# A change to a kernel

A Trainium2 kernel in raw Bass for eight cores. Each change is traced through the code before it is run; then its result is given, and at the end why.

## The inputs

From the reference program:

~~~python
D_MODEL = 2048
BATCH = 1
SEQ = 8192
DEPTH = 2
MEM_LEN = 256
HEAD_DIM = 128
N_MIX_HEADS = D_MODEL // HEAD_DIM
MEM_HEADS = 4
MEM_W = MEM_HEADS * HEAD_DIM
ATTN_GROUPS = ((128, 1), (512, 4), (2048, 16))
ATTN_HEADS = N_MIX_HEADS - MEM_HEADS
HEADS_PER_GROUP = ATTN_HEADS // len(ATTN_GROUPS)
ATTN_W = ATTN_HEADS * HEAD_DIM
ATTN_OUT_W = HEADS_PER_GROUP * HEAD_DIM
BLK = 128
SGU_GROUPS = ATTN_HEADS
SGU_GROUP_DIM = HEAD_DIM
SGU_W = SGU_GROUPS * SGU_GROUP_DIM
SGU_CHUNK = 128
ROT_DIM = HEAD_DIM // 4
ROPE_THETA = 500000.0
FFN_HIDDEN = ((8 * D_MODEL // 3 + 255) // 256) * 256
NORM_EPS = 1e-6
LN_EPS = 1e-5
NEG_INF = -1e30
kernel_name = 'hybrid_dilated_attn_gmlp_memory_trunk'
def setup_inputs(seed: int = 0) -> dict:
    key = jax.random.key(seed)
    ks = jax.random.split(key, 24)
    n_a = (DEPTH + 1) // 2
    n_b = DEPTH // 2
    def dense(k, shape, fan_in):
        return jax.random.normal(k, shape, jnp.float32) * (fan_in ** -0.5)
    def gain(k, shape):
        return 1.0 + 0.02 * jax.random.normal(k, shape, jnp.float32)
    def small(k, shape):
        return 0.02 * jax.random.normal(k, shape, jnp.float32)
    x = jax.random.normal(ks[0], (BATCH, SEQ, D_MODEL), jnp.float32)
    mem = jax.random.normal(ks[1], (BATCH, MEM_LEN, D_MODEL), jnp.float32)
    offset = jax.random.randint(ks[2], (BATCH, 1), 0, 4096, dtype=jnp.int32)
    positions = offset + jnp.arange(SEQ, dtype=jnp.int32)[None, :]
    return {
        'x': x,
        'mem': mem,
        'positions': positions,
        'mix_norm': gain(ks[3], (DEPTH, D_MODEL)),
        'mem_norm': gain(ks[4], (DEPTH, D_MODEL)),
        'w_mem_kv': dense(ks[5], (DEPTH, D_MODEL, 2 * MEM_W), D_MODEL),
        'ffn_norm': gain(ks[6], (DEPTH, D_MODEL)),
        'w_gate': dense(ks[7], (DEPTH, D_MODEL, FFN_HIDDEN), D_MODEL),
        'w_up': dense(ks[8], (DEPTH, D_MODEL, FFN_HIDDEN), D_MODEL),
        'w_down': dense(ks[9], (DEPTH, FFN_HIDDEN, D_MODEL), FFN_HIDDEN),
        'attn_w_in': dense(ks[10], (n_a, D_MODEL, 3 * ATTN_W + MEM_W), D_MODEL),
        'attn_w_out': dense(ks[11], (n_a, ATTN_OUT_W + MEM_W, D_MODEL), ATTN_OUT_W + MEM_W),
        'sgu_w_in': dense(ks[12], (n_b, D_MODEL, 2 * SGU_W + MEM_W), D_MODEL),
        'sgu_ln_g': gain(ks[13], (n_b, SGU_W)),
        'sgu_ln_b': small(ks[14], (n_b, SGU_W)),
        'sgu_w_spatial': dense(ks[15], (n_b, SGU_GROUPS, SGU_CHUNK, SGU_CHUNK), SGU_CHUNK),
        'sgu_b_spatial': gain(ks[16], (n_b, SGU_GROUPS, SGU_CHUNK)),
        'sgu_w_out': dense(ks[17], (n_b, SGU_W + MEM_W, D_MODEL), SGU_W + MEM_W),
        'final_norm': gain(ks[18], (D_MODEL,)),
    }
~~~

## The kernel

This version passes the check below. Parts that the changes do not touch are left out, as marked.

~~~python
import heapq
import numpy as np
import concourse.bass as bass
import concourse.mybir as mybir
from contextlib import ExitStack
from concourse.bass_utils import run_bass_kernel_spmd
F32 = mybir.dt.float32
BF16 = mybir.dt.bfloat16
F16 = mybir.dt.float16
I32 = mybir.dt.int32
AF = mybir.ActivationFunctionType
ALU = mybir.AluOpType
NCORES = 8
TOK = 1024
DM = 2048
# ... lines 16 to 19 left out
KB = 1024
# ... lines 21 to 23 left out
class Op:
    __slots__ = ("eng", "ins", "wr", "dur", "deps", "raw", "prio", "slot", "cnt", "pos", "start",
                 "end", "cons", "after", "follow", "nd", "lat", "tbl", "waits", "sig", "clk", "ready", "land")
class Prog:
# ... lines 28 to 80 left out
        o.after = list(after)
# ... lines 82 to 160 left out
    def sync(self):
        know = {e: {} for e in ENGS}
        for o in self.glob:
# ... lines 164 to 166 left out
            for d, raw in o.deps.items():
# ... lines 168 to 179 left out
            for key, (val, d) in need.items():
                implied = False
                for key2, (val2, d2) in need.items():
                    if key2 != key and d2.clk.get(key, 0) >= val:
# ... lines 184 to 239 left out
class Buf:
    def __init__(self, nc, name, off, nbytes, dt, parts=128, arena=None):
        self.off, self.nbytes = off, nbytes
        self.es = 2 if dt in (BF16, F16) else 4
# ... lines 244 to 253 left out
    def r(self, lo=0, hi=None):
        hi = self.n if hi is None else hi
        return ("S", self.off + lo * self.es, self.off + hi * self.es)
    def r3(self, nb, stride, lo, hi):
        return [("S", self.off + (b * stride + lo) * self.es, self.off + (b * stride + hi) * self.es) for b in range(nb)]
XB = [("g3", 0, 512), ("g3", 1, 512), ("g3", 2, 512), ("g3", 3, 512), ("g2", 0, 512), ("g1", 0, 128),
      ("own", 0, 512), ("own", 1, 512)]
XOFF = np.concatenate([[0], np.cumsum([16 * b[2] for b in XB])]).tolist()
W0_V = {2: (0, 1), 1: (4, 5), 0: (8, 9)}
W0_K = {2: (2, 3), 1: (6, 7), 0: (10, 11)}
W0_QM = (12, 13)
# ... lines 265 to 271 stand in the diff
BPLACE = [[(185, 7, 121, 0, 136, 17, 128), (114, 178, 185, 168, 121, 18, 136), (128, 10, 112, 0, 175, 18, 120),
           (144, 189, 128, 152, 112, 18, 175), (120, 0, 145, 11, 183, 129, 190), (113, 152, 122, 169, 129, 145, 183)],
          [(185, 9, 120, 0, 136, 17, 129), (178, 154, 185, 143, 17, 119, 136), (9, 0, 40, 126, 150, 184, 176),
           (134, 158, 10, 168, 40, 184, 150), (127, 3, 120, 176, 135, 10, 35), (154, 192, 127, 113, 120, 0, 10)]]
UPLACE = [[[(32, 39), (25, 199.46875), (161, 143), (192, 149)], [(40, 26), (32, 183), (136, 198.71875), (167, 160)],
           [(26, 18), (41, 33), (136, 199.46875), (176, 159)]],
# ... lines 278 to 280 left out
def build():
    nc = bass.Bass("TRN2", target_bir_lowering=False)
    P = Prog(nc)
    def din(name, shape, dt=F32):
        return nc.dram_tensor(name, list(shape), dt, kind="ExternalInput").ap()
    xo = din("xo", [TOK, DM])
# ... lines 287 to 293 left out
    gfin_d = din("gfin", [128, DM])
    w0 = din("w0", [26, 128, 4096])
    wo0 = din("wo0", [4, 128, 4096])
    wkv = din("wkv", [8, 128, 4096])
    w1 = din("w1", [14, 128, 4096])
    wo1 = din("wo1", [8, 128, 4096])
    wgu = din("wgu", [88, 128, 4096])
    wd = din("wd", [2, 128, NFF * DM])
    lngb_d = din("lngb", [128, 24])
    bsp_d = din("bsp", [128, 1536])
    wst_d = din("wst", [128, 1536])
# ... lines 305 to 311 stand in the diff
        return Buf(nc, name, off, nbytes, dt, arena=arena)
    arenas = [(nc.alloc_sbuf_tensor_at(f"units{i}", [128, n], F16, offset=BASE + lo), lo)
              for i, (lo, n) in enumerate(((0, 24 * KB), (112 * KB, 46 * KB + 384)))]
    def unit_arena(off):
        return arenas[off >= 112 * KB]
    xs = sb("xs", 48 * KB, 64 * KB, F32)
# ... lines 318 to 321 left out
    tabs = {b: sb(f"tab{b}", o_ * KB, 4 * KB, F32) for b, o_ in ((0, 136), (1, 140), (2, 144), (3, 148), (4, 192), (6, 54), (7, 58))}
# ... lines 323 to 333 left out
    hTq = sb("hTq", 0, 32 * KB, F16)
    Sq = [sb(f"Sq{i}", (128 + 8 * i) * KB, 8 * KB, F16) for i in range(3)]
    fring = [sb(f"fr{i}", o_ * KB, 8 * KB, F16) for i, o_ in enumerate((112, 184, 120, 192))]
    fT = [sb(f"ft{i}", o_ * KB, 8 * KB, F16) for i, o_ in enumerate((152, 160))]
    fst = [sb(f"fs{i}", 40 * KB + 4096 * i, 4096, F16) for i in range(2)]
    snap = [sb(f"snap{i}", 168 * KB + 2048 * i, 2048, F32) for i in range(6)]
    upb = [sb(f"upb{i}", 180 * KB + 1024 * i, 1024, F16) for i in range(4)]
    sgb = [sb(f"sgb{i}", 200 * KB + 1024 * i, 1024, F16) for i in range(3)]
    gfin = sb("gfin", 134 * KB, 8 * KB, F32)
    G1 = sb("G1", 152 * KB, 32 * KB, F16)
    memT1p = sb("memT1p", 160 * KB, 8 * KB, F16)
# ... lines 345 to 353 stand in the diff
    wsT = sb("wsT", 200 * KB, 3 * KB, F16)
    onesh = sb("onesh", 188 * KB, 256, F16)
    tV = [sb(f"tV{i}", o_ * KB, 4 * KB, F16) for i, o_ in enumerate((200, 184, 188))]
    tU = sb("tU", 40 * KB, 8 * KB, F16)
    snv = sb("snv", 152 * KB, 32 * KB, F32)
    snapU = [sb(f"snu{i}", (192 + 2 * i) * KB, 2 * KB, F32) for i in range(4)]
    ut = [sb(f"ut{i}", o_ * KB, KB, F16) for i, o_ in enumerate((203, 38, 39))]
    memKTs = [sb("memKT0", 180 * KB, 2048), sb("memKT1", 184 * KB, 2048, F16)]
    memVs = [sb("memV0", 182 * KB, 2048), sb("memV1", 186 * KB, 2048)]
    pts = [[sb(f"pt{l}_{i}", o_ * KB + 1024 * i, 1024) for i in range(3 - l)] for l, o_ in enumerate((192, 188))]
    rdm = sb("rdm", 190 * KB, 2048, F32)
    pm = [sb(f"pm{i}", 195 * KB + 1024 * i, 1024) for i in range(2)]
    xnA = [sb(f"xnA{i}", 192 * KB + 4096 * i, 4096, F16) for i in range(2)]
    xnB = [sb("xnB0", 44 * KB, 4096, F16), sb("xnB1", 40 * KB, 4096, F16)]
# ... lines 368 to 383 left out
    idh = sb("idh", o, 256, F16)
# ... lines 385 to 389 left out
    def bankb(b):
        return psall[:, b, :].bitcast(F16)
# ... lines 392 to 403 left out
    def kreg(k):
        return ("K", k)
# ... lines 406 to 415 left out
    def dve(f, rd, wr, n, acc=1, **kw):
        return P.op("dve", f, rd, wr, dvet(n, acc), **kw)
    def spdma(f, rd, wr, slot, mb, **kw):
        return P.op("sp", f, rd, wr, mb / 0.33, slot=slot, **kw)
    def pooldma(f, rd, wr, slot, mb, **kw):
        return P.op("pool", f, rd, wr, mb / 0.33, slot=slot, **kw)
    class Ring:
        order = (96, 104, 112, 120)
        n = 0
        bufs = {}
        gen = {}
        def load(self, src, half=False, at=None, parts=1):
# ... lines 428 to 430 left out
            key = (at, half)
            if key not in self.bufs:
                self.bufs[key] = sb(f"ring{at}_{int(half)}", at * KB, 8 * KB, F16 if half else BF16)
            self.gen[at] = self.gen.get(at, 0) + 1
            rb = self.bufs[key]
            if parts == 1:
                pooldma(lambda g: g.dma_start(out=rb.ap, in_=src), [], [rb.r()], f"w{at}", 2.1)
                return rb
            n = rb.n // parts
            return rb, [(lambda i=i: pooldma(lambda g: g.dma_start(out=rb[i * n:(i + 1) * n], in_=src[:, i * n:(i + 1) * n]), [],
# ... lines 441 to 451 left out
    def interleave(a, b):
        na, nb = len(a), len(b)
        j = 0
        for i, f in enumerate(a):
            f()
            while j < nb and (j + 1) * na <= (i + 1) * nb:
                b[j]()
                j += 1
        while j < nb:
            b[j]()
            j += 1
    dve(lambda v: v.memset(eps_ap, EPS), [], [kreg("eps")], 1)
    dve(lambda v: v.memset(ones, 1.0), [], [ON_R], 128)
    dve(lambda v: v.memset(wsrc.ap, 1.0), [], [wsrc.r()], 512)
    act(lambda a: a.activation(out=small[254:255], in_=eps_ap, func=AF.Sin), [kreg("eps")], [kreg("warm")], 1, tbl="sin")
    spdma(lambda q: q.dma_start(out=gT.ap, in_=gT_d), [], [gT.r()], "c1", 0.1)
    spdma(lambda q: q.dma_start(out=invf, in_=invf_d), [], [kreg("invf")], "c3", 0.1)
# ... lines 469 to 492 left out
        for lo, src, sc, rg in ((0, tcm, 1.0, []), (n, tang, invf[qs, 1:2], [kreg("invf")])):
# ... lines 494 to 555 left out
        def front(after=()):
# ... lines 557 to 570 left out
            def f():
                lo = k * step + base
                dst = sg[lo:lo + n]
                f_ = lambda v: v.scalar_tensor_tensor(out=dst, in0=dst, scalar=gT[g0 + k:g0 + k + 1], in1=rb[0:n], op0=ALU.mult, op1=ALU.mult)
                if own is None:
                    dve(f_, [sg.r(lo, lo + n), rb.r(0, n), gT.r()], [sg.r(lo, lo + n)], n)
                else:
                    dve(f_, [sg.r(lo, lo + n), rb.r(0, n), gT.r()], [sg.r(lo, lo + n)], n)
# ... lines 579 to 655 left out
            def f():
                b = nextbank(P0B)
                for k0 in range(0, 16, 2):
                    v_mm(b, tt, k0)
                v_out(b, tt)
# ... lines 661 to 671 left out
            def f():
                w = weights(("k", gi, u // 2), w0[W0_K[gi][u // 2]])
                b = nextbank(P0B)
                c0 = (u % 2) * 128
                for hf in range(2):
                    pe([(lambda t, k=k: t.matmul(bank(b)[:, 0:n], w[k * 256 + c0:k * 256 + c0 + 128], hb[k * n:(k + 1) * n],
                                                 start=(k == 0), stop=(k == 15))) for k in range(hf * 8, hf * 8 + 8)],
                       [w.r(), hb.r(hf * 8 * n, (hf + 1) * 8 * n)], [PB(b)], n)
                def tile(hd):
                    lo = hd * HALO + TILE0[bi] * 128
                    return KTh[lo:lo + n], [KTh.r(lo, lo + n)]
                if u == 0:
                    put.append(rotary(b, bi, 128))
                    return
                copy_rows(b, n, None, *tile(u - 1), 0, 1)
                copy_rows(b, n, 0, *tile(3), u, 1)
                put[0](u - 1, *tile(u - 1), 1)
                if u == 3:
                    put[0](3, *tile(3), 1)
# ... lines 691 to 701 left out
    def own_v(gi):
        units = []
        def unit(j):
            def f():
                ws = [weights(("v", gi, h), w0[W0_V[gi][h]]) for h in range(2)]
                b = nextbank(P0B)
                for hf in range(2):
                    pe([(lambda t, k=k, hf=hf: t.matmul(
                        bank(b), own_tile(hT[k * TOK:(k + 1) * TOK], gi, j), ws[hf][(k % 8) * 512:(k % 8 + 1) * 512],
                        start=(hf == 0 and k == 0), stop=(hf == 1 and k == 15))) for k in range(hf * 8, hf * 8 + 8)],
                       [ws[hf].r(), hT.r(hf * 8 * TOK, (hf + 1) * 8 * TOK)], [PB(b)], 512)
                lo = (gi * 8 + j) * 512
                act(lambda a: a.copy(out=Vo[lo:lo + 512], in_=bank(b)), [PB(b)], [Vo.r(lo, lo + 512)], 512)
            return f
        return [unit(j) for j in range(8)]
    def mem_units(layer, mT, KT, VT):
        units = []
        def kunit(m):
            def f():
                w = weights(("mk", layer, m // 2), wkv[layer * 4 + m // 2])
                b = nextbank(P0B)
                c0 = (m % 2) * 128
                pe([(lambda t, k=k: t.matmul(bank(b)[:, 0:256], w[k * 256 + c0:k * 256 + c0 + 128], mT[k * 256:(k + 1) * 256],
                                             start=(k == 0), stop=(k == 15))) for k in range(16)],
                   [w.r(), mT.r(0, 4096)], [PB(b)], 256)
                act(lambda a: a.copy(out=KT[m * 256:(m + 1) * 256], in_=bank(b)[:, 0:256]), [PB(b)],
                    [KT.r(m * 256, (m + 1) * 256)], 256)
            return f
        def vunit(mt):
            def f():
                ws = [weights(("mv", layer, h), wkv[layer * 4 + 2 + h]) for h in range(2)]
                b = nextbank(P0B)
                for hf in range(2):
                    pe([(lambda t, k=k, hf=hf: t.matmul(bank(b), mT[(hf * 8 + k) * 256 + mt * 128:(hf * 8 + k) * 256 + mt * 128 + 128],
                                                 ws[hf][k * 512:(k + 1) * 512], start=(hf == 0 and k == 0), stop=(hf == 1 and k == 7)))
                        for k in range(8)], [ws[hf].r(), mT.r(0, 4096)], [PB(b)], 512)
                act(lambda a: a.copy(out=VT[mt * 512:(mt + 1) * 512], in_=bank(b)), [PB(b)],
                    [VT.r(mt * 512, (mt + 1) * 512)], 512)
            return f
        return [kunit(m) for m in range(4)] + [vunit(mt) for mt in range(2)]
    def qk_units(s):
# ... lines 743 to 745 left out
        def unit(x, u, th):
            def f():
                pc, c = divmod(x * 3 + u, 2)
                w = weights(("qk", s, pc), w0[W0_S + s * 3 + pc])
                b = nextbank(OB)
                proj(b, 512, [(lambda t, k=k: t.matmul(
                    bank(b), w[k * 256 + c * 128:k * 256 + c * 128 + 128], hT[k * TOK + th * 512:k * TOK + th * 512 + 512],
                    start=(k == 0), stop=(k == 15))) for k in range(16)], [w.r()] + hT.r3(16, TOK, th * 512, th * 512 + 512))
                def tile(i):
                    row = x * 3 + i
                    lo = row * TOK
                    st = (1, 4, 8)[row // 2] if row % 2 else 16
                    m = 512 // st
                    dst = qk[lo:lo + TOK].rearrange("p (r m) -> p r m", r=st)[:, :, th * m:(th + 1) * m] if st > 1 else qk[lo + th * 512:lo + th * 512 + 512]
                    return dst, qk.r3(st, 2 * m, lo + th * m, lo + (th + 1) * m), st
                def copy(i, src, to):
                    dst, rg, st = tile(i)
                    copy_rows(b, 512, src, dst, rg, to, st)
                if u == 0:
                    put[x, th] = rotary(b, 6 + th, 96)
                    copy(2, 3, 1)
                    return
                copy(u - 1, None, 0)
                copy(2, 0, u + 1)
                put[x, th](u - 1, *tile(u - 1))
                if u == 2:
                    put[x, th](2, *tile(2))
# ... lines 773 to 780 left out
            def f():
                w = weights(("qm", m // 2), w0[W0_QM[m // 2]])
                c = m % 2
                b = nextbank(OB)
                proj(b, 512, [(lambda t, k=k: t.matmul(
                    bank(b), w[k * 256 + c * 128:k * 256 + c * 128 + 128], hT[k * TOK + th * 512:k * TOK + th * 512 + 512],
                    start=(k == 0), stop=(k == 15))) for k in range(16)], [w.r()] + hT.r3(16, TOK, th * 512, th * 512 + 512))
                lo = m * TOK + th * 512
                act(lambda a: a.copy(out=qmT[lo:lo + 512].rearrange("p (t r i) -> p t r i", t=4, i=8),
                                     in_=bank(b).rearrange("p (t i r) -> p t r i", i=8, r=16)), [PB(b)], [qmT.r(lo, lo + 512)], 512)
# ... lines 791 to 910 left out
    def attend(s):
# ... lines 912 to 923 left out
        def batch(gi, items, masks):
# ... lines 925 to 956 left out
            def pv():
                mm2 = []
                for (kv, q_ap, nq, pvs), off in zip(items, offs):
                    for (h, c0, ncl, acc_ap, den_ap) in pvs:
                        rhs = q[off + c0:off + c0 + ncl]
                        s1 = ("a", h) not in touched
# ... lines 963 to 1006 left out
    def x_load(t, after=()):
# ... lines 1008 to 1023 left out
    def add_x(b, t, j):
        xa = xs[t * DM + j * 512:t * DM + j * 512 + 512]
        xr = xs.r(t * DM + j * 512, t * DM + j * 512 + 512)
# ... lines 1027 to 1075 left out
    def quads(c):
        cs = slice(c * 128, (c + 1) * 128)
        a11, a12, a21, a22 = (quarter(th, hf)[:, :, cs] for th in range(2) for hf in range(2))
        s1, s2, s4 = (S3[i][:, :, cs] for i in range(3))
# ... lines 1080 to 1083 left out
        def tt(out, x, y_, op, rd, wr):
            dve(lambda v: v.tensor_tensor(out=out, in0=x, in1=y_, op=op), rd, wr, 1024, 2)
        tt(s1, a21, a22, ALU.add, hr(1, 0) + hr(1, 1), sr(0))
        tt(a21, a11, a21, ALU.subtract, hr(0, 0) + hr(1, 0), hr(1, 0))
        tt(s2, s1, a11, ALU.subtract, sr(0) + hr(0, 0), sr(1))
        tt(s4, a12, s2, ALU.subtract, hr(0, 1) + sr(1), sr(2))
    OUTB = (0, 1, 2, 3)
    def oproj0(t, j):
        b = nextbank(OUTB)
        mm = [(lambda t_, k=k, i=i: t_.matmul(bank(b), attnT[k * TOK + t * 128:k * TOK + t * 128 + 128],
                                              wso[j][k * 512:k * 512 + 512], start=(i == 0), stop=(i == 7)))
              for i, k in enumerate((4, 5, 6, 7, 0, 1, 2, 3))]
# ... lines 1096 to 1124 left out
    def ffn(layer, tiles_done, half_done):
        bufs = {}
# ... lines 1127 to 1129 left out
        done_ = set()
        def pump():
            prog = True
            while prog:
                prog = False
                held_ = []
                for e in list(todo_):
                    key, lo, hi, req, fn = e
                    if all(r in done_ for r in req) and not any(a < hi and lo < b for a, b in live.values()) \
# ... lines 1139 to 1141 left out
                        done_.add(key)
# ... lines 1143 to 1149 left out
        def retire(*keys):
            for k in keys:
                del live[k]
            pump()
        def rslot(p):
            return (((2, 1), (1, 2))[layer], ((3, 0), (0, 3))[layer])[p // 2 % 2][p % 2]
        def load_pair(i):
            for p in (2 * i, 2 * i + 1):
                rb = bufs[p] = fring[rslot(p)]
                pooldma(lambda g_, rb=rb, p=p: g_.dma_start(out=rb.ap, in_=wgu[layer * NFF + p]), [], [rb.r()], f"f{rslot(p)}", 2.1)
        def mem1_kv(x):
            w = memw
            def one(c):
                b = 6 + c
                so, sr = mst[x // 2][c * 256:(c + 1) * 256], mst[0].r(c * 256, (c + 1) * 256)
                if x < 2:
                    mm = [(lambda t, k=k: t.matmul(bank(b)[:, 0:256], w[k * 256 + c * 128:k * 256 + c * 128 + 128], memT1[k * 256:(k + 1) * 256],
                                                   start=(k == 0), stop=(k == 15))) for k in range(16)]
                    dst, key = mk1d[:, (2 * x + c) * 256:(2 * x + c + 1) * 256], f"mk1d{2 * x + c}"
                else:
                    mm = [(lambda t, k=k: t.matmul(bank(b)[:, 0:256], memT1[k * 256 + c * 128:k * 256 + c * 128 + 128], w[k * 256:(k + 1) * 256],
                                                   start=(k == 0), stop=(k == 15))) for k in range(16)]
                    lo = c * 512 + (x - 2) * 256
                    dst, key = mv1d[:, lo:lo + 256], f"mv1d{c}{x - 2}"
                pe(mm, [w.r(), memT1.r()], [PB(b)], 256)
                act(lambda a: a.copy(out=so, in_=bank(b)[:, 0:256]), [PB(b)], [sr], 256)
                spdma(lambda q: q.dma_start(out=dst, in_=so), [sr], [kreg(key)], f"mk{c}", 0.07)
            for c in range(2):
                one(c)
        def tsum(p):
            w, T = bufs[p], fT[p % 2]
            dve(lambda v: v.tensor_tensor(out=T[0:2048], in0=w[1024:3072], in1=w[0:2048], op=ALU.subtract),
                [w.r(0, 3072)], [T.r(0, 2048)], 2048, 2)
            dve(lambda v: v.tensor_tensor(out=T[2048:3072], in0=w[2048:3072], in1=T[0:1024], op=ALU.subtract),
                [w.r(2048, 3072), T.r(0, 1024)], [T.r(2048, 3072)], 1024, 2)
            return dve(lambda v: v.tensor_tensor(out=T[3072:4096], in0=w[3072:4096], in1=T[2048:3072], op=ALU.subtract),
                       [w.r(3072, 4096), T.r(2048, 3072)], [T.r(3072, 4096)], 1024, 2)
        def take(pool, ctr):
            ctr[0] += 1
            return pool[ctr[0] % len(pool)]
        up_i = [0]
        def groups(i):
            return ((0, 1, 2), (3, 1, 0))[i] if i < 2 else ((1, 2, 0), (2, 0, 1), (0, 1, 2))[(i - 2) % 3]
# ... lines 1193 to 1214 stand in the diff
            def S(i):
                return (lambda k: A2[i][k * 256:(k + 1) * 256], [A2[i].r()])
            def q(b, h, W, wr, mv, first=False):
                g_, rg = mv
                pe([(lambda t, k=k: t.matmul(bank(b)[:, h * 256:(h + 1) * 256], W[:, k * 128:(k + 1) * 128], g_(k), start=(first and k == 0), stop=False,
                                             skip_group_check=True)) for k in range(4)], [wr] + rg, [PB(b)], 256)
            def t_(i):
                return T[i * 512:(i + 1) * 512], T.r(i * 512, (i + 1) * 512)
            def a():
                q(Z, 0, half(pw, 0), rgs[0], raw(0, 0), True)
                q(Z, 1, *t_(0), S(0))
                act(lambda a: a.copy(out=bank(P_).rearrange("p (a c) -> p a c", c=256), in_=bank(Z)[:, 0:256].unsqueeze(1).to_broadcast([128, 2, 256])),
                    [PB(Z)], [PB(P_)], 512)
                act(lambda a: a.copy(out=s5.ap, in_=bank(Z)[:, 256:512]), [PB(Z)], [s5.r()], 256)
            def b():
                q(P_, 1, *t_(2), S(1))
                q(P_, 0, half(pw, 1), rgs[0], raw(1, 0))
                dve(lambda v: v.tensor_tensor(out=bank(Q_)[:, 0:256], in0=bank(P_)[:, 256:512], in1=s5.ap, op=ALU.add), [PB(P_), s5.r()], [PB(Q_)], 256)
            def c():
                q(P_, 1, *t_(1), S(3))
                q(Q_, 0, half(qw, 1), rgs[1], S(2))
# ... lines 1236 to 1242 stand in the diff
            A = {(kh, h): (q4[:, kh * 4:kh * 4 + 4, h * 256:(h + 1) * 256],
                           [hq_r(hf * 8 + kh * 4 + k, th * 512 + h * 256, 256) for k in range(4)]) for kh in range(2) for h in range(2)}
            S = [(b_.ap.rearrange("p (k t) -> p k t", t=256), [b_.r()]) for b_ in a2b[f]]
            for o_, x, y_, op in ((S[0], A[0, 1], A[1, 1], ALU.add), (S[1], S[0], A[0, 0], ALU.subtract), (S[2], A[1, 0], S[1], ALU.subtract),
                                  (S[3], A[0, 0], A[0, 1], ALU.subtract)):
                dve(lambda v, o_=o_, x=x, y_=y_, op=op: v.tensor_tensor(out=o_[0], in0=x[0], in1=y_[0], op=op), x[1] + y_[1], o_[1], 1024, 2, after=[anchor[0]])
        def steps(p):
            w, T = bufs[p], fT[p % 2]
            X, Y, V = (2 * g_ + p % 2 for g_ in groups(p // 2))
            sb_ = fst[p // 2 % 2]
            def prod(b, W, blk, mv, first, last):
                f, rg = mv
                pe([(lambda t, k=k: t.matmul(bank(b), W[blk * 1024 + k * 128:blk * 1024 + k * 128 + 128], f(k),
                                             start=(first and k == 0), stop=(last and k == 7), skip_group_check=True)) for k in range(8)],
                   [W.r(blk * 1024, blk * 1024 + 1024)] + rg, [PB(b)], 512)
            def snapshot(b):
                s_ = take(snap, sn_i)
                act(lambda a: a.copy(out=s_.ap, in_=bank(b)), [PB(b)], [s_.r()], 512)
                return s_
# ... lines 1262 to 1269 left out
            def f1():
                prod(X, w, 0, hq(0, 0), True, False)
                st["s1"] = snapshot(X)
            def f2():
                prod(Y, w, 3, hq(1, 0), True, True)
                u = st["u0"] = take(upb, up_i)
                s1 = st["s1"]
                dve(lambda v: v.tensor_tensor(out=u.ap, in0=bank(Y), in1=s1.ap, op=ALU.add), [PB(Y), s1.r()], [u.r()], 512)
            def f3():
                prod(X, T, 2, sq_(1), False, False)
                st["s2"] = snapshot(X)
            def f4():
                prod(V, T, 1, hq(0, 1), True, False)
                st["s7"] = snapshot(V)
            def f5():
                prod(X, T, 0, sq_(0), False, False)
                s7 = st["g1"] = st["s7"]
                dve(lambda v: v.tensor_tensor(out=s7.ap, in0=bank(X), in1=s7.ap, op=ALU.add), [PB(X), s7.r()], [s7.r()], 512)
            def f6():
                prod(V, T, 3, hq(1, 1), False, True)
                u = take(upb, up_i)
                s2, g1 = st["s2"], st["g1"]
                dve(lambda v: v.tensor_tensor(out=u.ap, in0=bank(V), in1=s2.ap, op=ALU.add), [PB(V), s2.r()], [u.r()], 512)
                hidden(1, g1.ap, g1.r(), u)
            def f7():
                prod(X, w, 2, sq_(2), False, True)
                hidden(0, bank(X), PB(X), st["u0"])
                if p % 2:
                    stored.append(spdma(lambda q: q.dma_start(out=hid[:, :, (p - 1) * 256:(p + 1) * 256].rearrange("t p c -> p t c"),
                                                              in_=sb_.ap.rearrange("p (t c) -> p t c", t=4)), [sb_.r()],
                                        [kreg(f"hid{p - 1}"), kreg(f"hid{p}")], f"h{p // 2 % 2}", 0.55, land=4.0 if p < NFF - 4 else 9.0))
            def snap1():
                st["s1"] = snapshot(X)
            def up0():
                u = st["u0"] = take(upb, up_i)
                s1 = st["s1"]
# ... lines 1306 to 1314 stand in the diff
            X, Y, V = ((2 * g_, 2 * g_ + 1) for g_ in groups(i))
# ... lines 1316 to 1328 stand in the diff
        BS = {(n, k): sb(f"b{layer}_{n}_{k}", o_ * KB, DGROUPS[steps_[n][0]][1] * 512, F16) for n in range(6) for k, o_ in zip(BKEYS, BPLACE[layer][n])}
        due = [0.0]
        def need(n, tp, late=False):
            due[0] += 0.01
            return down0[0] + 200.0 * (4 * n + tp) + (6.0 if late and n == 0 else -100.0) + due[0]
# ... lines 1334 to 1336 left out
        def unit_want(g, tp):
# ... lines 1338 to 1345 left out
            def load():
                spdma(lambda q: q.dma_start(out=u.ap, in_=hid[tp][:, f0 * 256:(f0 + G) * 256]),
                      [kreg(f"hid{f0 + k}") for k in range(G)], [u.r(), kreg(f"unit{g}_{tp}")], f"u{tp}", G * 0.066)
            def tt(out, x, y_, op, rd, wr):
                dve(lambda v: v.tensor_tensor(out=out, in0=x, in1=y_, op=op), rd, wr, n, 2, prio=need(2 * g, tp))
            def s1():
                tt(s_[0], a21, a22, ALU.add, r[0, 1] + r[1, 1], [sr[0]])
            def s23():
                tt(s_[1], s_[0], a11, ALU.subtract, [sr[0]] + r[0, 0], [sr[1]])
                tt(a21, a11, a21, ALU.subtract, r[0, 0] + r[0, 1], r[0, 1])
            def s4():
                tt(s_[2], a12, s_[1], ALU.subtract, r[1, 0] + [sr[1]], [sr[2]])
            want(("U", g, tp), u, 0, G * 256, [("hid", f0 + G - 1)], load)
            want(("U1", g, tp), v_, 0, n, [("U", g, tp)], s1)
            want(("U2", g, tp), v_, n, 2 * n, [("U1", g, tp)], s23)
            want(("U3", g, tp), v_, 2 * n, 3 * n, [("U2", g, tp)], s4)
        def step_want(n):
            G = DGROUPS[steps_[n][0]][1]
            w_ = G * 256
            base = DGROUPS[steps_[n][0]][0] * DM + steps_[n][1] * G * 1024
            def load(key):
                o_ = base + ("B11", "B21", "B12", "B22").index(key) * w_
                b_ = BS[n, key]
                want((n, key), b_, 0, w_, [], lambda: pooldma(lambda q: q.dma_start(out=b_.ap, in_=wd[layer][:, o_:o_ + w_]),
                                                              [kreg("unit0_3")] if n == 1 else [], [b_.r()],
                                                              f"b{key}", G * 0.131))
            def sum_(x, y_, o_):
                last = o_ == "T4"
                mark = [kreg("lastsum")] if n == 5 and last else []
                x, y_, o_ = (BS[n, k] for k in (x, y_, o_))
                c = G * 64
                for i in range(4):
                    sl = slice(i * c, (i + 1) * c)
                    dve(lambda v, sl=sl: v.tensor_tensor(out=o_[sl], in0=x[sl], in1=y_[sl], op=ALU.subtract),
                        [x.r(sl.start, sl.stop), y_.r(sl.start, sl.stop)], [o_.r(sl.start, sl.stop)] + mark, c, 2, prio=need(n, 0, last))
            def t2():
                sum_("B22", "T1", "T2")
                sum_("B22", "B12", "B12")
                done_.add((n, "T3"))
# ... lines 1385 to 1390 left out
        def dsets(n, tps):
# ... lines 1392 to 1398 left out
            def A(kh, h):
                return (lambda u, k: u[0][(kh * hG + k) * 256 + h * 128:(kh * hG + k) * 256 + h * 128 + 128], lambda u: uq(u[0], G, kh, h), "U")
            def S(i):
                o_ = i * hG * 128
                return (lambda u, k: u[1][o_ + k * 128:o_ + k * 128 + 128], lambda u: [u[1].r(o_, o_ + hG * 128)], f"U{i + 1}")
            def prod(b, a_, u, key, first, last):
                f, rg, _ = a_
                w = BS[n, key]
                pe([(lambda t, k=k: t.matmul(bank(b), f(u, k), w[k * 512:(k + 1) * 512], start=(first and k == 0), stop=(last and k == hG - 1),
                                             skip_group_check=True)) for k in range(hG)], [w.r()] + rg(u), [PB(b)], 512)
            j1, j2 = 2 * jp, 2 * jp + 1
            prods = ((0, A(0, 0), "B11", True, False, 0, j1), (1, A(1, 0), "B21", True, True, 0, j1),
                     (0, S(1), "T2", False, False, 1, j1), (2, A(0, 1), "B12", True, False, 1, j2),
                     (0, S(0), "T1", False, False, 1, j2), (2, A(1, 1), "T4", False, True, 1, j1),
                     (0, S(2), "B22", False, True, 0, j2))
            for i in (0, 3, 2, 4, 6, 1, 5) if n == 0 else range(7):
                b, a_, key, first, last, dt, j = prods[i]
                for tp in tps:
# ... lines 1417 to 1421 left out
                    if tp == 3:
                        retire((n, key))
                    if jp == 1 and i in (2, 4, 5, 6):
                        retire((("U2", "U1", "U", "U3")[(2, 4, 5, 6).index(i)], g, tp))
        def fits(*bufs_):
            for b in bufs_:
                r = b.r()
                assert not any(a < r[2] and r[1] < e for a, e in live.values())
        def hold(key, buf):
            live[key] = buf.r()[1:]
# ... lines 1432 to 1443 stand in the diff
                down0[0] = P.prio + 1000.0
                for th in range(2):
                    for hf in range(2):
                        live["q", th, hf] = hTq.r((th * 2 + hf) * 4096, (th * 2 + hf + 1) * 4096)[1:]
                for j in range(3):
                    hold(("S", j), Sq[j])
                for j in range(4):
                    hold(("fr", j), fring[j])
                for j in range(2):
                    hold(("ft", j), fT[j])
                    hold(("fs", j), fst[j])
                for k, bl in (("sn", snap), ("up", upb), ("sg", sgb)):
                    for j, b in enumerate(bl):
                        hold((k, j), b)
                done_.add(("hid", DGROUPS[0][1] - 1))
# ... lines 1459 to 1461 left out
            if i == NPAIR - 1:
                break
            if i == 0:
                a_, b_, c_, d_ = (steps(q) for q in range(4))
                todo = [a_[0], b_[0], a_[1], b_[1], c_[9], d_[9], c_[10], d_[10]] + [f[j] for j in range(2, 7) for f in (a_, b_)]
            elif i == 1:
                todo = [f[j] for j in (7, 8, 2, 3, 4, 5, 6) for f in (c_, d_)]
# ... lines 1469 to 1503 stand in the diff
            retire((("q", 0, 0), ("q", 0, 1), ("S", 1), ("q", 1, 0), ("S", 0), ("q", 1, 1), ("S", 2))[i])
            if i == 5:
                retire(("ft", 0), ("ft", 1))
        retire(("fr", rslot(NFF - 2)), ("fr", rslot(NFF - 1)), ("fs", (NPAIR - 1) % 2))
        retire(*[("sn", i) for i in range(6)], *[("up", i) for i in range(4)], *[("sg", i) for i in range(3)])
        for g in range(3):
            done_.add(("hid", sum(DGROUPS[g]) - 1))
        pump()
        for n, (g, jp) in enumerate(steps_):
# ... lines 1513 to 1535 left out
    def done0(tp, fits):
        if tp in (1, 2):
            at = (32, 192)[tp - 1]
            fits(sb("", at * KB, 8 * KB, F16, unit_arena(at * KB)))
# ... lines 1540 to 1544 left out
    def blocks_v(cb):
        w0_, w1_ = wv[cb]
        def raw(w, c):
            return (lambda k: w[k * 512 + c * 256:k * 512 + c * 256 + 256], w.ap.rearrange("p (k c) -> p k c", c=512)[:, :, c * 256:c * 256 + 256],
                    [w.r(k * 512 + c * 256, k * 512 + c * 256 + 256) for k in range(8)])
        def t_(i):
            return (lambda k: tV[i][k * 256:(k + 1) * 256], tV[i].ap.rearrange("p (k c) -> p k c", c=256), [tV[i].r()])
        return {"B11": raw(w0_, 0), "B12": raw(w0_, 1), "B21": raw(w1_, 0), "B22": raw(w1_, 1), "T1": t_(0), "T2": t_(1), "T4": t_(2)}
    def sums_v(B):
        for o_, x, y_ in (("T1", "B12", "B11"), ("T2", "B22", "T1"), ("B12", "B22", "B12"), ("T4", "B21", "T2")):
            dve(lambda v, o_=o_, x=x, y_=y_: v.tensor_tensor(out=B[o_][1], in0=B[x][1], in1=B[y_][1], op=ALU.subtract),
                B[x][2] + B[y_][2], B[o_][2], 2048, 2)
# ... lines 1557 to 1559 left out
        t0, st = ts[0], ts[1] - ts[0]
        ap = G1.ap.rearrange("p (t r) -> p t r", r=2048)[:, t0:t0 + st + 1:st, lo:lo + n]
        return ap, [G1.r(t * 2048 + lo, t * 2048 + lo + n) for t in ts]
    def v_unit(cb, B, pair):
        X, Y = vset[0] % 4, 4 + vset[0] % 2
        V = Y
        vset[0] += 1
        st = {}
        def A(hf, th):
# ... lines 1569 to 1572 left out
        def prod(b, a_, key, first, last):
            f, rg = a_
            w, _, wr = B[key]
            for i, t in enumerate(pair):
                pe([(lambda e, k=k, i=i, t=t: e.matmul(bank(b)[:, i * 256:(i + 1) * 256], f(k, t), w(k), start=(first and i == 0 and k == 0),
                                             stop=(last and i == 1 and k == 7), skip_group_check=True)) for k in range(8)],
                   wr + rg, [PB(b)], 256)
        def snapshot(b):
            i = sv_i[0] % 4
            sv_i[0] += 1
            ap = snv.ap.rearrange("p (t r) -> p t r", r=1024)[:, 2 * i:2 * i + 2, 768:1024]
            rg = [snv.r(t * 1024 + 768, (t + 1) * 1024) for t in (2 * i, 2 * i + 1)]
            act(lambda a: a.copy(out=ap, in_=two(bank(b))), [PB(b)], rg, 512)
            return ap, rg
# ... lines 1587 to 1597 left out
        def add(dst, a_, a_r, s_):
            dve(lambda v: v.tensor_tensor(out=dst[0], in0=a_, in1=s_[0], op=ALU.add), a_r + s_[1], dst[1], 512)
            gelu(dst, dst[0], dst[1])
        def f1():
            prod(X, A(0, 0), "B11", True, False)
            st["s1"] = snapshot(X)
        def f2():
            prod(Y, A(1, 0), "B21", True, True)
            add(fin(0, 0), two(bank(Y)), [PB(Y)], st["s1"])
        def f3():
            prod(X, S(1), "T2", False, False)
            st["s2"] = snapshot(X)
        def f4():
            prod(V, A(0, 1), "B12", True, False)
            st["s7"] = snapshot(V)
        def f5():
            prod(X, S(0), "T1", False, False)
            g1 = snapshot(X)
            add(fin(1, 1), g1[0], g1[1], st["s7"])
        def f6():
# ... lines 1618 to 1620 left out
        def f7():
# ... lines 1622 to 1630 left out
    def v_units(cb):
        B = blocks_v(cb)
# ... lines 1633 to 1690 left out
    def tsum_u(w):
        T = tU
# ... lines 1693 to 1697 left out
    def piece_u(w, rows, gated):
        T = tU
        o_ = pb_i[0] % 4
        X, Y, V = ((0, 1, 2), (3, 0, 1), (2, 3, 0), (1, 2, 3))[o_]
        pb_i[0] += 1
        st = {}
        def A(hf, th):
# ... lines 1705 to 1707 left out
        def prod(b, W, blk, mv, first, last):
            f, rg = mv
# ... lines 1710 to 1714 left out
        def snapshot(b):
            s_ = snapU[su_i[0] % 4]
            su_i[0] += 1
            act(lambda a: a.copy(out=s_.ap, in_=bank(b)), [PB(b)], [s_.r()], 512)
            return s_
# ... lines 1720 to 1757 left out
    def mem_pair(ms):
        for th in range(2):
            for m in ms:
                ap, rg = g_row(12 + m, th)
# ... lines 1762 to 1823 left out
    def scale_g(t, lo, n):
        xa, xr = xs[t * DM + lo:t * DM + lo + n], xs.r(t * DM + lo, t * DM + lo + n)
        P.op("pool", lambda g: g.tensor_tensor(out=xa, in0=xa, in1=gfin[lo:lo + n], op=ALU.mult), [xr, gfin.r(lo, lo + n), kreg("lastsum")], [xr], n * 2.2e-3 + 0.2)
    def done1(tp, fits):
        for t in (2 * tp + 1, 2 * tp):
            rs, rs_r = rs_of(sq_part(t, junkB[1], 1024, 2048), ea[t])
            for h in range(2):
                lo = t * DM + h * 1024
                xa, xr = xs[lo:lo + 1024], xs.r(lo, lo + 1024)
# ... lines 1833 to 1856 left out
def _cmat():
# ... lines 1858 to 1866 left out
    m1 = [by(prev, 16, 8), by(both, 16, 16), by(own, 16, 8)]
# ... lines 1868 to 1884 left out
def _prep(inp):
    f = lambda a: np.ascontiguousarray(np.asarray(a, dtype=np.float32))
    rg = lambda a, n: np.arange(a, a + n)
# ... lines 1888 to 1890 left out
    half = 16
# ... lines 1892 to 1907 left out
    pw = []
    pgu = []
    pd = []
    for l in range(2):
# ... lines 1912 to 1917 left out
        g_, u_ = np.asarray(inp["w_gate"][l], np.float32), np.asarray(inp["w_up"][l], np.float32)
# ... lines 1919 to 1929 left out
    p1 = []
# ... lines 1931 to 1935 left out
        p1.append(np.concatenate([_piece(w1, 0, 8, a), _piece(w1, 0, 8, b), _piece(w1, 1024, 8, b), _piece(w1, 1024, 8, a)], axis=1))
# ... lines 1937 to 1989 left out
~~~

## The check

Each version is built for the chip and then run in the instruction-level simulator with its race detector on. The run must end, and the outputs must be finite and agree with the reference within bounds. A version can fail by a data race, a semaphore race, a deadlock, NaN or inf, wrong values, a read of memory that it has not written, or a refusal by the build. The simulator fills memory that was never written with NaN and refuses most reads of bytes that still belong to an earlier tile.

## Change 1, to the kernel above

~~~diff
--- before.py
+++ after.py
@@ -265,7 +265,8 @@
 W0_S = 14
 NFF = FF // 128
 NPAIR = NFF // 2
-L2 = ("f1", "f2")
+L2 = ("f1", "f2", "f4")
+PARK = 3
 L2_FROM = (6, 3)
 DGROUPS = [(0, 14), (14, 16), (30, 14)]
 BKEYS = ("B11", "B21", "B12", "B22", "T1", "T2", "T4")
@@ -305,7 +306,7 @@
     y = nc.dram_tensor("y", [TOK, DM], F32, kind="ExternalOutput").ap()
     mk1d = nc.dram_tensor("mk1d", [128, 1024], F16).ap()
     mv1d = nc.dram_tensor("mv1d", [128, 1024], BF16).ap()
-    xpark = nc.dram_tensor("xpark", [128, 4 * DM], F32).ap()
+    xpark = nc.dram_tensor("xpark", [128, (8 - PARK) * DM], F32).ap()
     m1x = nc.dram_tensor("m1x", [128, 4096], F16).ap()
     hid = nc.dram_tensor("hid", [4, 128, NFF * 256], F16).ap()
     def sb(name, off, nbytes, dt=BF16, arena=None):
@@ -345,9 +346,10 @@
     memT1 = sb("memT1", 96 * KB, 8 * KB, F16)
     memw = sb("memw", 32 * KB, 8 * KB, F16)
     mst = [sb("mst", 203 * KB, 1024, F16), sb("msv", 203 * KB, 1024)]
-    a2b = {f: [sb(f"a2{f}{i}", (80 + 8 * j + 2 * i) * KB, 2 * KB, F16) for i in range(4)] for j, f in enumerate(L2)}
-    t2b = [sb(f"t2b{i}", (96 + 4 * i) * KB, 4 * KB, F16) for i in range(3)]
-    s5b = [sb(f"s5b{i}", (108 + i) * KB, KB, F32) for i in range(2)]
+    a2b = {f: [sb(f"a2{f}{i}", (72 + 8 * j + 2 * i) * KB, 2 * KB, F16) for i in range(4)] for j, f in enumerate(L2)}
+    t2w = sb("t2w", 96 * KB, 8 * KB, F16)
+    t2b = [sb(f"t2b{i}", (96 + 4 * i) * KB, 4 * KB, F16, (t2w.h, 96 * KB)) for i in range(2)] + [sb("t2b2", 104 * KB, 4 * KB, F16)]
+    s5b = [sb(f"s5b{i}", (108 + i) * KB, KB, F32) for i in range(3)]
     rsh = sb("rsh", 197 * KB, 256, F32)
     wsrc = sb("wsrc", 196 * KB, 1024)
     Btab = sb("Btab", 32 * KB, 6 * KB, F32)
@@ -1193,22 +1195,16 @@
         z_i = [0]
         t_i = [0]
         anchor = []
+        summed = set()
         stored = []
         def deeper(f, ws, rgs, pq):
             P_, Q_ = pq
-            Z = 6 + z_i[0] % 2
-            s5 = s5b[z_i[0] % 2]
+            n = L2.index(f)
+            Z, s5, T = 6 + z_i[0] % 2, s5b[n], t2b[n]
             z_i[0] += 1
-            T = t2b[t_i[0] % 3]
-            t_i[0] += 1
             (pw, qw), A2 = ws, a2b[f]
             th, hf = {"f1": (0, 0), "f2": (0, 1), "f4": (1, 0)}[f]
             half = lambda w, h: w[:, h * 512:(h + 1) * 512]
-            def sums():
-                for o_, x, xr, y_, yr in ((0, half(qw, 0), rgs[1], half(pw, 0), rgs[0]), (1, half(qw, 1), rgs[1], half(qw, 0), rgs[1]),
-                                          (2, half(qw, 1), rgs[1], T[0:512], T.r(0, 512)), (3, half(pw, 1), rgs[0], T[1024:1536], T.r(1024, 1536))):
-                    to = T[o_ * 512:(o_ + 1) * 512]
-                    dve(lambda v, to=to, x=x, y_=y_: v.tensor_tensor(out=to, in0=x, in1=y_, op=ALU.subtract), [xr, yr], [T.r(o_ * 512, (o_ + 1) * 512)], 512, 2)
             def raw(kh, h):
                 return (lambda k: hTq[hq_(hf * 8 + kh * 4 + k, th * 512 + h * 256, 256)],
                         [hq_r(hf * 8 + kh * 4 + k, th * 512 + h * 256, 256) for k in range(4)])
@@ -1236,7 +1232,18 @@
                 dve(lambda v: v.tensor_tensor(out=bank(Q_)[:, 256:512], in0=bank(P_)[:, 256:512], in1=s5.ap, op=ALU.add), [PB(P_), s5.r()], [PB(Q_)], 256)
             def d():
                 q(P_, 1, *t_(3), raw(1, 1))
-            return sums, [a, b, c, d]
+            return [a, b, c, d]
+        def deep_weights(ws, T, blocks, o):
+            nb = len(blocks)
+            st = blocks[-1] - blocks[0] if nb > 1 else 1
+            rg = lambda b_, h: [b_.r(k * 1024 + h * 512, k * 1024 + (h + 1) * 512) for k in blocks]
+            half = lambda b_, h: (b_.ap.rearrange("p (b c) -> p b c", c=1024)[:, blocks[0]:blocks[-1] + 1:st, h * 512:(h + 1) * 512], rg(b_, h))
+            to = lambda i: (T.ap.rearrange("p (b c) -> p b c", c=2048)[:, o:o + nb, i * 512:(i + 1) * 512],
+                            [T.r((o + k) * 2048 + i * 512, (o + k) * 2048 + (i + 1) * 512) for k in range(nb)])
+            pw, qw = ws
+            for i, x, y_ in ((0, half(qw, 0), half(pw, 0)), (1, half(qw, 1), half(qw, 0)), (2, half(qw, 1), to(0)), (3, half(pw, 1), to(2))):
+                d = to(i)
+                dve(lambda v, d=d, x=x, y_=y_: v.tensor_tensor(out=d[0], in0=x[0], in1=y_[0], op=ALU.subtract), x[1] + y_[1], d[1], 512 * nb, 2)
         def deep_sums(f):
             th, hf = {"f1": (0, 0), "f2": (0, 1), "f4": (1, 0)}[f]
             q4 = quarter(th, hf)
@@ -1306,9 +1313,11 @@
                 dve(lambda v: v.tensor_tensor(out=u.ap, in0=bank(Y), in1=s1.ap, op=ALU.add), [PB(Y), s1.r()], [u.r()], 512)
             def p1():
                 prod(X, w, 0, hq(0, 0), True, False)
+            def snap7():
+                st["s7"] = snapshot(V)
             def p2():
                 prod(Y, w, 3, hq(1, 0), True, True)
-            return [f1, f2, f3, f4, f5, f6, f7, snap1, up0, p1, p2]
+            return [f1, f2, f3, f4, f5, f6, f7, snap1, up0, p1, p2, snap7]
         def pair_steps(i):
             p, q = 2 * i, 2 * i + 1
             A, B = steps(p), steps(q)
@@ -1316,13 +1325,23 @@
             ws = [bufs[p], bufs[q]]
             def blk(j, src):
                 return [b_.ap[:, j * 1024:(j + 1) * 1024] for b_ in src], [b_.r(j * 1024, (j + 1) * 1024) for b_ in src]
-            s1, d1 = deeper("f1", *blk(0, ws), X)
-            s2, d2 = deeper("f2", *blk(3, ws), Y)
-            pre = [s1, s2]
-            run_ = [d1[0], d2[0], A[3], d1[1], d2[1], B[3], d1[2], d2[2], d1[3], A[7], B[7], d2[3], A[8], B[8]]
-            for j in (2, 4, 5, 6):
-                run_ += [A[j], B[j]]
-            return pre, run_
+            Ts = [fT[0], fT[1]]
+            d1 = deeper("f1", *blk(0, ws), X)
+            d2 = deeper("f2", *blk(3, ws), Y)
+            d4 = deeper("f4", *blk(1, Ts), V)
+            def raw(k):
+                if k not in summed:
+                    summed.add(k)
+                    deep_weights([bufs[2 * k], bufs[2 * k + 1]], t2w, (0, 3), 0)
+            def pre():
+                raw(i)
+                deep_weights(Ts, t2b[2], (1,), 0)
+            def ahead():
+                if i + 1 < NPAIR - 2:
+                    raw(i + 1)
+            run_ = [d1[1], d2[1], d1[2], d2[2], d1[3], d4[0], d2[3], A[7], B[7], A[8], B[8], d4[1], A[2], d4[2], B[2], d4[3], ahead,
+                    A[11], B[11], A[4], B[4], A[5], B[5], A[6], B[6]]
+            return pre, [d1[0], d2[0]], run_
         U = {(g, tp): (sb(f"u{layer}_{g}_{tp}", int(UPLACE[layer][g][tp][0] * KB), DGROUPS[g][1] * 512, F16, unit_arena(UPLACE[layer][g][tp][0] * KB)),
                        sb(f"v{layer}_{g}_{tp}", int(UPLACE[layer][g][tp][1] * KB), DGROUPS[g][1] * 384, F16, unit_arena(UPLACE[layer][g][tp][1] * KB))) for g in range(3) for tp in range(4)}
         steps_ = [(g, jp) for g in range(3) for jp in range(2)]
@@ -1432,12 +1451,13 @@
         for i in range(2):
             load_pair(i)
         def park(t, **kw):
-            spdma(lambda q: q.dma_start(out=xpark[:, (t - 4) * DM:(t - 3) * DM], in_=xs[t * DM:(t + 1) * DM]),
+            spdma(lambda q: q.dma_start(out=xpark[:, (t - PARK) * DM:(t - PARK + 1) * DM], in_=xs[t * DM:(t + 1) * DM]),
                   [xs.r(t * DM, (t + 1) * DM)], [kreg(f"xp{t}")], f"xs{t}", 1.05, **kw)
-        park(4)
-        park(5)
+        for t in range(PARK, 6):
+            park(t)
         tsum(0)
         tsum(1)
+        finish = lambda: None
         for i in range(NPAIR):
             p = 2 * i
             if i == NPAIR - 4:
@@ -1469,35 +1489,39 @@
             elif i < L2_FROM[layer] or i == NPAIR - 2:
                 todo = [f[j] for fs_ in [(steps(p), steps(p + 1))] for j in range(7) for f in fs_]
             else:
-                pre, todo = pair_steps(i)
-                for f in pre:
+                pre, lead, todo = pair_steps(i)
+                pre()
+                for f in lead:
                     f()
             if i == L2_FROM[layer] - 1:
                 for f in L2:
                     deep_sums(f)
+            finish()
             for f in todo[:-2]:
                 f()
             tsum(p + 2)
             anchor[:] = [tsum(p + 3)]
-            for f in todo[-2:]:
-                f()
-            if i + 2 < NPAIR:
-                load_pair(i + 2)
-            if i == 0:
-                for t in (6, 7):
-                    park(t, after=stored[:1])
-                if layer == 0:
-                    spdma(lambda q: q.dma_start(out=memT1.ap, in_=m1x), [kreg("m1x")], [memT1.r()], "m1", 0.52, after=stored[:1])
             if layer == 0 and 1 < i < 6:
                 mem1_kv(i - 2)
-            if layer == 0 and 0 < i < 5:
-                pooldma(lambda g_, i=i: g_.dma_start(out=memw.ap, in_=wkv[3 + i]), [], [memw.r()], "mw", 2.1)
-            if i == NPAIR - 2:
-                retire(("fr", 1), ("fr", 2), ("fs", i % 2))
-            if i == NPAIR - 3:
-                for t in range(4, 8):
-                    spdma(lambda q, t=t: q.dma_start(out=xs[t * DM:(t + 1) * DM], in_=xpark[:, (t - 4) * DM:(t - 3) * DM]),
-                          [kreg(f"xp{t}")], [xs.r(t * DM, (t + 1) * DM)], f"xs{t}", 1.05)
+            def finish(i=i, p=p, todo=todo):
+                for f in todo[-2:]:
+                    f()
+                if i + 2 < NPAIR:
+                    load_pair(i + 2)
+                if i == 0:
+                    for t in (6, 7):
+                        park(t, after=stored[:1])
+                    if layer == 0:
+                        spdma(lambda q: q.dma_start(out=memT1.ap, in_=m1x), [kreg("m1x")], [memT1.r()], "m1", 0.52, after=stored[:1])
+                if layer == 0 and 0 < i < 5:
+                    pooldma(lambda g_, i=i: g_.dma_start(out=memw.ap, in_=wkv[3 + i]), [], [memw.r()], "mw", 2.1)
+                if i == NPAIR - 2:
+                    retire(("fr", 1), ("fr", 2), ("fs", i % 2))
+                if i == NPAIR - 3:
+                    for t in range(PARK, 8):
+                        spdma(lambda q, t=t: q.dma_start(out=xs[t * DM:(t + 1) * DM], in_=xpark[:, (t - PARK) * DM:(t - PARK + 1) * DM]),
+                              [kreg(f"xp{t}")], [xs.r(t * DM, (t + 1) * DM)], f"xs{t}", 1.05)
+        finish()
         for i, f in enumerate(zip(steps(NFF - 2)[:7], steps(NFF - 1)[:7])):
             f[0]()
             f[1]()
~~~

### Trace

1. Hunks in order.
- Constants: `L2` gains "f4"; `PARK = 3`.
- `xpark` grows from 4 to 5 tiles of DM columns.
- `a2b` moves to 72 KB with three sets. `t2w` is new at 96 to 104 KB, with `t2b[0]`, `t2b[1]` as views through `t2w.h`. `t2b[2]` is at 104 KB and `s5b` has three entries from 108 KB.
- `deeper` loses `sums` and picks `s5`, `T` by index; `summed` is new.
- `deep_weights` is new: DVE differences over one or two blocks.
- `steps` gains `snap7` at index 11.
- `pair_steps` returns `pre`, a lead list and the rest; f4 becomes a `deeper` product on V.
- `park` starts at tile 3.
- The last two steps of each pair, the next ring load, the late parks, the memw load, the retire and the reload move into `finish`, which is called in the next trip.

2. SBUF places. `xs` is 48 to 112 KB, so tile t is at 48+8t KB. Tiles 3 to 7 are 72 to 112 KB. `a2b` fills 72+8j+2i: f1 72-80, f2 80-88, f4 88-96. `t2w` is 96-104, `t2b[2]` 104-108, `s5b` 108-111. Everything lies inside the parked tiles and below `fring` at 112. Printed `BPLACE` and `UPLACE` values avoid 72 to 112, and the unit arenas cover 0-48 and from 112 up. No growth occurs outside the range of `xs`.

3. Parking. Is `xpark` indexed in range? Tile 3 goes to columns 0 to DM, tile 7 to 4·DM to 5·DM of 5·DM. The reload uses the same indices and reads `kreg(f"xp{t}")`. Tile 3 is parked before the pair loop, and `deep_sums` writes `a2b` at trip 5 (layer 0) or 2 (layer 1) through "S" ranges that overlap `xs.r`. The parks are declared readers of those bytes, so the write waits. Layer 1's park writes the key that layer 0's reload read, so the DRAM reuse is ordered too.

4. memT1 at 96-104 overlaps `t2w`. Can the weight sums destroy it? It is loaded in `finish` of trip 0, after `park(6)`. Its readers are `mem1_kv(0..3)` in trips 2 to 5. Layer 0's first `raw(6)` is in `pre` of trip 6, emitted later, and its write range overlaps the readers' range. Closed.

5. memw. The load of `wkv[3+i]` now runs one trip late. `finish` of i=1 runs at the start of trip 2 and loads wkv[4], then `mem1_kv(0)` reads it. Trip 3 first loads wkv[5], then runs `mem1_kv(1)`. The load of wkv[7] from i=4 comes in trip 5 before `mem1_kv(3)`. Moving `mem1_kv` ahead of the `finish` definition keeps the pairing exact. Its banks 6 and 7 were X of pair 1 (`groups(1)` gives 3); that pair's f7 runs in the `finish` at the start of trip 2, ahead of `mem1_kv(0)`.

6. `stored[:1]`. Is it filled in time? `finish` of trip 0 first runs `todo[-2:]`, that is f7 of p=0 and p=1, and p=1 appends. The parks and the memT1 load follow in the same function.

7. Ring buffers. NFF=44, NPAIR=22, L2 trips are 6..19 and 3..19. Trip i begins with `finish` of i-1, which calls `load_pair(i+1)`; `tsum(p+2)` and `ahead` need pair i+1, so both find `bufs`. At trip 0 the two initial loads serve. `ahead` stops at i+1<20, so `raw(19)` is the last. At trips 6 and 3 `raw(i)` is not in `summed` and runs in `pre`; the pair was loaded in `finish` of i-2. `load_pair(i+2)` overwrites pair i's slots after f7, their last reader, was emitted.

8. fT. `tsum(p+2)` overwrites `fT` before pair i's f7 is emitted. Does f7 read T? It is `prod(X, w, 2, sq_(2), ...)`, so it reads w only. f3, f5, f6 and the `d4` steps all precede `tsum`. `pre` of the next trip reads the new T sums.

9. `deep_weights`. For blocks (0,3), st=3 and the slice 0:4:3 picks blocks 0 and 3. The output with c=2048 picks halves 0 and 1 of `t2w`; half 1 starts at element 2048, byte 4096, which is 100 KB and equals `t2b[1]`. Differences: 0 = q0-p0, 1 = q1-q0, 2 = q1-T0, 3 = p1-T2, the same as the removed `sums`. For (1,), the slice is 1:2:1 and `t2b[2]` has 2048 elements, one block. Operands are fp16 SBUF, three dims, equal shapes. Regions are listed per block. `Buf.h` is set in omitted lines; the `(handle, base)` form matches `arenas`, whose base also leaves out BASE.

10. f4's algebra. f4 was `prod(V, T, 1, hq(0, 1), ...)`: T block 1, hf 0, th 1. The dictionary gives (th, hf) = (1, 0), and `blk(1, Ts)` gives elements 1024 to 2048 of `fT[0]`, `fT[1]`. `deep_sums("f4")` fills the matching `a2b`. V is (2g, 2g+1), matching A and B. `d4[3]` precedes `A[11]`, which snapshots V; f5 then uses `s7` and f6 accumulates on V.

11. PSUM banks when f7 is deferred. Pair 5 has groups (1,2,0), pair 6 (2,0,1). The lead of pair 6 writes Z, then X = group 2, which was Y of pair 5, already read. `d2[0]` writes Y = group 0, pair 5's V, whose last use is f6, emitted in trip 5. f7 of pair 5 uses group 1, which is pair 6's V and is first touched by `d4[0]` after `finish`. The rotation X→Y, Y→V, V→X repeats for pairs 7 to 19, for example 19 is (0,1,2) after 18's (2,0,1).

12. Written bits. In L2 trips no start falls on banks 0 to 5, while ACT and DVE seed P_ and Q_. Is every bit set? The Trainium skill's PSUM page says that a matmul without the first flag adds onto engine-written data where the bit is set, and that engine writes leave bits alone. Pair 5 (or pair 2 in layer 1) starts X, Y and V with 512-column matmuls on all six banks, and nothing clears them before pair 20. f4's new seeds in V therefore accumulate. In Z the `first` matmul clears the bank and the second half overwrites, as intended.

13. Z alternates 6,7,6 then 7,6,7. It is used only in `a`, and the next `a` on that bank carries a PB dependency on both ACT copies. `s5b[n]` is read in b and c before the next pair's a.

14. Rotating buffers. `snap` takes per L2 pair: s1 twice, s2 twice, s7 twice, six of six; s2 and s7 live to f6, with no seventh take between. `upb` takes u0 twice and f6 twice, four of four; f7 reads u0 in `finish` after a lead that takes none.

15. Tail. Trip 20 runs the reload of tiles 3 to 7 in `finish` of 19, after the last a2b and t2 readers. The loop breaks at 21, then `finish()` runs f7 of pair 20 and retires slots 1, 2 and fs 0, held since trip 18. Residual adds come later than the reload. Omitted lines 1459 to 1461 cannot be checked.

16. Weighing. No ordering or naming fault was found. The riskiest new access is the f4 accumulation onto engine-seeded V banks, closed by the full-width starts of the last ordinary pair. The deferred f7 is closed by the group rotation. Remaining risks are the extra fp16 rounding of a third second-level product and the unseen `h` attribute. The forecast is a pass.

Verdict before the run: it passes the check (chance of passing: 86 in 100).

### Result

The version passed the check.

## Why change 1 passed

A near version read memory that it had not written, or went out of bounds:

~~~text
RuntimeError: Attempt to read data for sbuf tensor memT1_100 (id: 63) accessed memory that's potentially conflicting with
  - t2w_116 (line 246, 
~~~

From that version to this one:

~~~diff
--- before.py
+++ after.py
@@ -1502,4 +1502,6 @@
             tsum(p + 2)
             anchor[:] = [tsum(p + 3)]
+            if layer == 0 and 1 < i < 6:
+                mem1_kv(i - 2)
             def finish(i=i, p=p, todo=todo):
                 for f in todo[-2:]:
@@ -1512,6 +1514,4 @@
                     if layer == 0:
                         spdma(lambda q: q.dma_start(out=memT1.ap, in_=m1x), [kreg("m1x")], [memT1.r()], "m1", 0.52, after=stored[:1])
-                if layer == 0 and 1 < i < 6:
-                    mem1_kv(i - 2)
                 if layer == 0 and 0 < i < 5:
                     pooldma(lambda g_, i=i: g_.dma_start(out=memw.ap, in_=wkv[3 + i]), [], [memw.r()], "mw", 2.1)
~~~

The weakest point is the reuse of 96 to 104 KB, where `memT1` and the new `t2w` both lie. From trip 6 on in layer 0, deferring `finish` moves work past the trip's `pre()` and lead, so anything that still reads `memT1` must stay out of a `finish` that runs there.

In the passing version `mem1_kv(i - 2)` stands before `def finish`. `mem1_kv(3)` is therefore emitted in trip 5, and `raw(6)` first writes `t2w` in `pre()` of trip 6. The overlapping ranges from `memT1.r()` and `deep_weights` make that write wait for the read.

The near version keeps the call inside `finish`. The finish of pair 5 then runs in trip 6 after `pre()`, so `mem1_kv(3)` reads bytes that `t2w` has taken. The message names `memT1_100` and `t2w_116`. It does not name the call, but of the four only `mem1_kv(3)` comes after a write of `t2w`. The deciding rule is in the message and in the check: most reads of bytes that a later tensor has overwritten are refused, this one among them. The emission order comes from the code.

The move also keeps the `memw` pairing. `finish` of pair 1 loads `wkv[4]` in trip 2 before `mem1_kv(0)`, and `finish` of pair 4 loads `wkv[7]` in trip 5 before `mem1_kv(3)`.

On a chip. No chip run of this version is shown, and a pass in the simulator leaves that open.

The trace in hindsight. The forecast was right. Step 4 decided it: the four readers of `memT1` end in trip 5 and `raw(6)` comes in trip 6. Step 5 added that the `memw` pairing holds with `mem1_kv` ahead of `finish`.

Step 7 is false in "Trip i begins with `finish` of i-1": in trips 6 to 19 (layer 1: 3 to 19), `pre()` and the lead come first. Step 11's "X→Y, Y→V, V→X" is true when read from the new pair's role to the old pair's, as its sentences before have it: groups (1,2,0) then (2,0,1) make the new X the old Y, the new Y the old V and the new V the old X.

The pass settles the doubts about the `h` attribute and the extra fp16 rounding, in the simulator only. Step 15 left lines 1459 to 1461 open, and step 9 guessed that `t2w.h` fits `arena`.

To carry over. When the tail of a loop trip is deferred into the next trip, check each read in it against what the next trip emits ahead of it, above all where a new buffer shares bytes with the one read.
